# A change to a kernel

A Trainium2 kernel in Tile. Each change is traced through the code before it is run; then its result is given, and at the end why.

## The inputs

From the reference program:

~~~python
D_MODEL = 1024
BATCH = 1
SEQ = 512
DEPTH = 1
CTX_LEN = 256
GRID_W = 64
N_MOD = 6
EPS = 1e-6
MASK_VALUE = -1e30
CONV_W = 512
CONV_K = 3
HG_HEADS = 4
HG_DK = 128
HG_DV = 128
HG_WK = HG_HEADS * HG_DK
HG_WV = HG_HEADS * HG_DV
HG_CHUNK = 64
NA_HEADS = 8
NA_HD = 64
NA_W = NA_HEADS * NA_HD
WIN_R = 8
WIN_C = 16
QB_C = 16
KB_C = WIN_C + QB_C
N_EXPERTS = 16
CAP_FACTOR = 2
F_EXPERT = 2048
IN_WIDTHS = (CONV_W, CONV_W, CONV_W, HG_WK, HG_WV, HG_WK, HG_WK, HG_WV, NA_W, NA_W, NA_W, D_MODEL, D_MODEL, D_MODEL)
N_IN = sum(IN_WIDTHS)
IN_SPLITS = tuple(sum(IN_WIDTHS[:i + 1]) for i in range(len(IN_WIDTHS) - 1))
kernel_name = 'hybrid_conv_hgrn2_natten_ecmoe_dit'
_drawn_inputs = setup_inputs
def setup_inputs(seed: int = 0) -> dict:
    key = jax.random.key(seed)
    ks = jax.random.split(key, 24)
    D = D_MODEL
    def nrm(k, shape, s):
        return jax.random.normal(k, shape, jnp.float32) * s
    return {
        'x': nrm(ks[0], (BATCH, SEQ, D), 1.0),
        'c': nrm(ks[1], (BATCH, D), 1.0),
        'ctx': nrm(ks[2], (BATCH, CTX_LEN, D), 1.0),
        'c_ctx': nrm(ks[3], (D,), 1.0),
        'w_mod': nrm(ks[4], (DEPTH, D, N_MOD * D), 0.5 * D ** -0.5),
        'b_mod': nrm(ks[5], (DEPTH, N_MOD * D), 0.02),
        'norm1': 1.0 + nrm(ks[6], (DEPTH, D), 0.02),
        'w_in': nrm(ks[7], (DEPTH, D, N_IN), D ** -0.5),
        'conv_w': nrm(ks[8], (DEPTH, CONV_K, CONV_W), CONV_K ** -0.5),
        'hg_lb_logits': nrm(ks[9], (DEPTH, 2, HG_WK), 1.0),
        'hg_norm': 1.0 + nrm(ks[10], (DEPTH, HG_DV), 0.02),
        'na_q_norm': 1.0 + nrm(ks[11], (DEPTH, NA_HD), 0.02),
        'na_k_norm': 1.0 + nrm(ks[12], (DEPTH, NA_HD), 0.02),
        'na_rpb': nrm(ks[13], (DEPTH, NA_HEADS, 2 * WIN_R - 1, 2 * WIN_C - 1), 0.02),
        'w_br_a': nrm(ks[14], (DEPTH, CONV_W, D), CONV_W ** -0.5),
        'w_br_b': nrm(ks[15], (DEPTH, HG_WV, D), HG_WV ** -0.5),
        'w_br_c': nrm(ks[16], (DEPTH, NA_W, D), NA_W ** -0.5),
        'w_out': nrm(ks[17], (DEPTH, D, D), D ** -0.5),
        'norm2': 1.0 + nrm(ks[18], (DEPTH, D), 0.02),
        'w_router': nrm(ks[19], (DEPTH, D, N_EXPERTS), D ** -0.5),
        'w_e_gate': nrm(ks[20], (DEPTH, N_EXPERTS, D, F_EXPERT), D ** -0.5),
        'w_e_up': nrm(ks[21], (DEPTH, N_EXPERTS, D, F_EXPERT), D ** -0.5),
        'w_e_down': nrm(ks[22], (DEPTH, N_EXPERTS, F_EXPERT, D), F_EXPERT ** -0.5),
    }
def setup_inputs(seed=0):
    import zlib
    import numpy as np
    out = dict(_drawn_inputs(seed))
    spreads = {}
    factors = {'ctx': 13.239,
     'b_mod': 2.716,
     'norm1': 6.904,
     'hg_norm': 64.0,
     'na_q_norm': 64.0,
     'na_k_norm': 64.0,
     'na_rpb': 64.0,
     'norm2': 50.122,
     'c_ctx': 4.175}
    for name, (base, spread) in spreads.items():
        noise = np.random.default_rng([zlib.crc32(name.encode()), seed]).standard_normal(out[name].shape)
        drawn = base * np.exp(spread * noise) if base else spread * noise
        out[name] = jnp.asarray(drawn.astype(out[name].dtype))
    for name, factor in factors.items():
        out[name] = (out[name] * factor).astype(out[name].dtype)
    return out
~~~

## The kernel

This version passes the check below. Parts that the changes do not touch are left out, as marked.

~~~python
from contextlib import ExitStack
import numpy as np
import concourse.bass as bass
import concourse.tile as tile
from concourse import mybir
from concourse.masks import make_identity
from concourse._compat import with_exitstack
F32 = mybir.dt.float32
F32R = mybir.dt.float32r
U8 = mybir.dt.uint8
U32 = mybir.dt.uint32
AF = mybir.ActivationFunctionType
# ... lines 13 to 15 left out
D = 1024
T = 512
TC = 256
KT = D // 128
# ... lines 20 to 29 left out
NA_ = 20
NY = 16
def chunk_columns():
    off = {}
    o = 0
    for name, w in (("ab", 512), ("ac", 512), ("au", 512), ("hq", 512), ("hi", 512), ("ff", 512), ("fb", 512),
# ... lines 36 to 40 left out
    seq += [("hq", 0), ("hg", 0), ("hi", 0), ("hi", 1), ("hi", 2), ("hi", 3), ("ff", 0), ("fb", 0)]
    for h in range(1, HEADS):
        seq += [("ff", h), ("fb", h), ("hq", h), ("hg", h)]
# ... lines 44 to 56 left out
def bias_index():
    qr, qc = np.divmod(np.arange(128), 16)
    blk, rest = np.divmod(np.arange(256), 64)
    kr, kc = np.divmod(rest, 8)
# ... lines 61 to 86 left out
def layout(inp):
    a = {k: np.asarray(v) for k, v in inp.items()}
    f = np.float32
    kt = lambda v: v.reshape(KT, 128).T
# ... lines 91 to 93 left out
    out["cc"] = np.stack([kt(a["c"][0]), kt(a["c_ctx"])], axis=2)
    out["w_mod"] = a["w_mod"][0]
# ... lines 96 to 102 left out
    out["w_in"] = w.reshape(KT, 128, 34, 256).transpose(2, 1, 0, 3).reshape(34, 128, KT * 256)
    wb = np.stack([a["w_br_a"][0], a["w_br_b"][0], a["w_br_c"][0]])
    out["w_br"] = wb.reshape(3, 4, 128, 8, 128).transpose(3, 2, 0, 1, 4).reshape(8, 128, 12 * 128)
    out["w_out"] = a["w_out"][0].reshape(KT, 128, 4, 256).transpose(2, 1, 0, 3).reshape(4, 128, KT * 256)
    out["w_router"] = a["w_router"][0].reshape(KT, 128, NE).transpose(1, 0, 2).reshape(128, KT * NE)
    rp = np.concatenate([a["na_rpb"][0].reshape(NAH, 15 * 31), np.full((NAH, 1), NEG, f)], axis=1)
    out["bias"] = rp[:, bias_index().reshape(-1)].reshape(NAH, 128, 768)
# ... lines 110 to 129 left out
def mixer_moe(ctx: ExitStack, tc: tile.TileContext, a, out):
    nc = tc.nc
    V, S, G, PE, SP = nc.vector, nc.scalar, nc.gpsimd, nc.tensor, nc.sync
    def pool(name, bufs=1, side="left", **k):
        p = tc.tile_pool(name=name, bufs=bufs, side=side, **k)
        return p, p.__enter__()
    psum = ctx.enter_context(tc.tile_pool(name="psum", bufs=1, space=PSUM))
    pbufs = {"pj": 3, "hg": 2, "tp": 1, "acc": 2}
    def bank(tag):
        return psum.tile([128, 512], F32, tag=tag, name=tag, bufs=pbufs[tag])
    per = ctx.enter_context(tc.tile_pool(name="per", bufs=1, side="left"))
    str_ = ctx.enter_context(tc.tile_pool(name="stream", bufs=1, side="left", reuse_waits="tile"))
    p3, genb = pool("genb", side="left", reuse_waits="tile")
    p2, gen = pool("gen", side="right", reuse_waits="tile")
    order = tc.manual_schedule()
    order.__enter__()
    def g512(dt=F32):
        return gen.tile([128, 512], dt, tag="g", name="g", bufs=NA_)
    def y512(dt=F32):
        return genb.tile([128, 512], dt, tag="y", name="y", bufs=NY)
    def t16(tag, dt=F32):
        return str_.tile([128, 4096], dt, tag=tag, name=tag, bufs={"A": 2, "W": 3, "C": 1}[tag])
    def small(shape, name, dt=F32):
        return per.tile(shape, dt, name=name)
    def weave(fg, bg):
        total = sum(c for c, _ in fg)
        done, n = 0.0, 0
        for c, f in fg:
            f()
            done += c
            while n < len(bg) and (n + 1) * total <= done * len(bg) + 1e-6:
                if bg[n] is not None:
                    bg[n]()
                n += 1
        for f in bg[n:]:
            if f is not None:
                f()
    xt = [[y512() for _ in range(2)] for _ in range(6)]
    def load_x(i):
        src = a["x"][i * 128:(i + 1) * 128] if i < 4 else a["ctx"][(i - 4) * 128:(i - 3) * 128]
        for hf in range(2):
            SP.dma_start(out=xt[i][hf], in_=src[:, hf * 512:(hf + 1) * 512])
    cc = small([128, KT, 2], "cc")
    SP.dma_start(out=cc, in_=a["cc"])
# ... lines 174 to 176 left out
    SP.dma_start(out=vecs, in_=a["vecs"])
    consts = small([128, 7, 128], "consts")
    wr_sb = small([128, KT, NE], "wr_sb")
    ones, sel0, sel32, sel64, sel96, tri = [consts[:, i] for i in range(1, 7)]
    zsel = [consts[:, 0, 32 * i:32 * i + 32] for i in range(3)]
    esel = small([128, 3, 128], "esel", F32R)
    def bias_row(g):
        t = g512()
        SP.dma_start(out=t, in_=bass.AP(tensor=a["b_mod"].tensor, offset=a["b_mod"].offset + g * 2048,
                                        ap=[[512, 4], [0, 32], [1, 512]]))
        return t
    wm0 = []
    def load_mod0(k):
        if k % 2 == 0:
            t = (per.tile([128, 4096], F32, tag="acc", name="wm", bufs=1) if k == 6 else
                 t16(("A", "A", "C")[k // 2]))
            wmt.append(t.rearrange("p (u c) -> p u c", u=2))
        wm = wmt[-1][:, k % 2]
        SP.dma_start(out=wm, in_=a["w_mod"][k * 128:(k + 1) * 128, 0:2048])
        wm0.append(wm)
    wmt = []
    for k in range(8):
        if k == 6:
            brow0 = bias_row(0)
        load_mod0(k)
    ident = small([128, 128], "ident")
    make_identity(nc, ident)
    cs = g512()[:, 0:256].rearrange("p (k c) -> p k c", c=32)
# ... lines 205 to 211 stand in the diff
        V.tensor_tensor(b, v, r, op=ALU.mult)
        V.scalar_tensor_tensor(b, b, -0.5, r, op0=ALU.mult, op1=ALU.mult)
        V.scalar_tensor_tensor(r, b, 1.5, r, op0=ALU.add, op1=ALU.mult)
    ssq = small([128, 6, 2], "ssq")
    v1 = small([128, 6], "v1")
    sd1, r1, b1 = small([128, 6], "sd1"), small([128, 6], "r1"), small([128, 6], "b1")
    xT, xcT = [None] * 8, [None] * 4
    def stats(i):
        for hf in range(2):
            dump = g512()
            S.activation(dump, xt[i][hf], AF.Square, accum_out=ssq[:, i, hf:hf + 1])
    def scales(lo, hi):
        sl = slice(lo, hi)
        V.tensor_tensor(v1[:, sl], ssq[:, sl, 0], ssq[:, sl, 1], op=ALU.add)
        V.tensor_scalar(v1[:, sl], v1[:, sl], 1.0 / D, EPS, op0=ALU.mult, op1=ALU.add)
        rsqrt_newton(v1[:, sl], sd1[:, sl], r1[:, sl], b1[:, sl])
        for hf in range(2):
            for i in range(lo, hi):
                V.tensor_scalar(xt[i][hf], xt[i][hf], r1[:, i:i + 1], None, op0=ALU.mult)
    for i in range(4):
        stats(i)
    scales(0, 4)
    for hf in range(2):
        for kk in range(4):
            pt = bank("pj")
# ... lines 237 to 241 left out
    def ctx_rows(i):
        def f():
            hf, k2 = divmod(i, 2)
            pt = bank("tp")
            for u in range(2):
                for v in range(2):
                    PE.transpose(pt[:, 256 * u + 128 * v:256 * u + 128 * v + 128],
                                 xt[4 + v][hf][:, 256 * k2 + 128 * u:256 * k2 + 128 * u + 128], ident)
            xcT[i] = g512()
            (S.copy if i % 2 else V.tensor_copy)(xcT[i], pt)
# ... lines 252 to 255 left out
    V.tensor_tensor(lbe, lbl, lbl, op=ALU.subtract)
# ... lines 257 to 259 left out
    V.tensor_tensor(lbe, lbe, lbr, op=ALU.mult)
    lb = small([128, 8], "lb")
    V.tensor_tensor(lb, lbe, lbe, op=ALU.subtract)
    olb = small([128, 8], "olb")
    V.tensor_scalar(olb, lb, -1.0, 1.0, op0=ALU.mult, op1=ALU.add)
    nolb = small([128, 8], "nolb")
    V.tensor_scalar(nolb, lb, 1.0, None, op0=ALU.subtract)
    qn8 = small([128, 1], "qn8")
    V.tensor_scalar(qn8, qnw, 0.125, None, op0=ALU.mult)
    def mod_mm(pm, k, wm):
        for j in range(4):
            PE.matmul(pm[32 * j:32 * j + 32], cs[:, k], wm[j], start=(k == 0), stop=(k == KT - 1))
    def mod_rows(pm, brow, keep=False):
        mr = small([128, 512], "mod_r") if keep else g512()
        V.tensor_tensor(mr, pm, brow, op=ALU.add)
        return mr
    def mod_cols(g, mr):
        pt = bank("tp")
# ... lines 278 to 283 left out
    for c in range(22):
        stream.append((a["w_in"][c], 2048))
    c = 22
    for dt in range(KT):
        while 2 * (c - 22) < 3 * dt + 3:
            stream.append((a["w_in"][c], 2048))
            c += 1
        stream.append((a["w_br"][dt], 1536))
    for q in range(4):
        stream.append((a["w_out"][q], 2048))
    raws, parts = {}, {}
    wtiles = []
    def load_item(n):
        if n < len(stream) and n not in raws:
            src, w = stream[n]
            if not wtiles:
                wtiles.append(t16("W").rearrange("p (u c) -> p u c", u=2))
            raws[n] = wtiles[0][:, n % 2]
            SP.dma_start(out=raws[n][:, :w], in_=src)
    def split_item(n):
# ... lines 304 to 306 left out
        def piece(p):
            def f():
                if p == 0:
                    while len(wtiles) < 3:
                        wtiles.append(t16("W", F32R).rearrange("p (u c) -> p u c", u=2))
                    parts[n] = [t[:, n % 2] for t in wtiles[1:]]
                hi, lo = parts[n]
                sl = slice(w * p, w * p + w)
                S.copy(hi[:, sl], raws[n][:, sl])
                V.tensor_tensor(lo[:, sl], raws[n][:, sl], hi[:, sl].bitcast(F32), op=ALU.subtract)
            return f
        return [piece(p) for p in range(4)]
    pm = bank("acc")
# ... lines 320 to 323 left out
    SP.dma_start(out=consts, in_=a["consts"][:, 0:896].rearrange("p (a b) -> p a b", b=128))
    for k in range(KT):
        mod_mm(pm, k, [wm0[k][:, 512 * j:512 * j + 512] for j in range(4)])
    mod0 = mod_cols(0, mod_rows(pm, brow0))
    ga1 = small([128, KT, 2], "ga1")
    V.scalar_tensor_tensor(ga1, mod0[:, 8:16], 1.0, norm1.unsqueeze(2).broadcast_to([128, KT, 2]),
                           op0=ALU.add, op1=ALU.mult)
    hT = [t16("A", F32R).rearrange("p (k t) -> p k t", k=KT) for _ in range(2)]
    hC_ = t16("C", F32R).rearrange("p (v k t) -> p v k t", v=2, k=KT)
# ... lines 333 to 335 left out
    def modulate(k):
        g_, b_ = ga1[:, k, 0:1], mod0[:, k, 0:1]
        hx[k] = g512()
        V.tensor_scalar(hx[k], xT[k], g_, b_, op0=ALU.mult, op1=ALU.add)
        S.activation(hT[0][:, k], xT[k], AF.Identity, scale=g_, bias=b_)
# ... lines 341 to 343 left out
    for k in range(KT):
        if k + 1 < KT:
            modulate(k + 1)
        (G if k % 2 else V).tensor_tensor(hT[1][:, k], hx.pop(k), hT[0][:, k].bitcast(F32), op=ALU.subtract)
# ... lines 348 to 352 left out
    def modulate_ctx(k):
        def f():
            src = xcT[k // 2][:, 256 * (k % 2):256 * (k % 2) + 256]
            V.tensor_scalar(src, src, ga1[:, k, 1:2], mod0[:, k, 1:2], op0=ALU.mult, op1=ALU.add)
            S.copy(hC[0][:, k], src)
            G.tensor_tensor(hC[1][:, k], src, hC[0][:, k].bitcast(F32), op=ALU.subtract)
        return f
    ctx_bg = [None] * 9 + [ctx_rows(i) for i in range(4)]
    ctx_bg += [modulate_ctx(k) for k in range(KT)]
    PASSES = ((0, 0), (0, 1), (1, 0))
    def use_item(n, blocks):
        todo = split_item(n + 1)
        steps = []
        flat = [st for b in blocks for st in b]
        at = {int(p * len(flat) / 6): p for p in range(4)}
        for i, (c, f) in enumerate(flat):
            def g(i=i, f=f):
                if i == 0:
                    load_item(n + 1)
                    load_item(n + 2)
                f()
                if i in at and at[i] < len(todo):
                    todo[at[i]]()
            steps.append((c, g))
        return steps
    def w3(n):
        return [t.rearrange("p (k c) -> p k c", k=KT) for t in parts[n]]
    LAG = 2
    def proj(n, b, evac, with_ctx=False):
        st = {}
        def mm(dst, src, k):
            w = w3(n)
            for p, (wi, xi) in enumerate(PASSES):
                PE.matmul(dst, w[wi][:, k, 128 * b:128 * b + 128], src[xi][:, k], start=(k == 0 and p == 0),
                          stop=(k == KT - 1 and p == 2))
        def step(k):
            def f():
                if k == 0:
                    st["l"] = bank("pj")
                mm(st["l"], hT, k)
                if with_ctx:
                    for c in range(k - LAG, k - LAG + 1) if k < KT - 1 else range(k - LAG, KT):
                        if c == 0:
                            st["c"] = bank("pj")[:, :256]
                        if c >= 0:
                            mm(st["c"], hC, c)
                if k == KT - 1:
                    evac(st["l"], st["c"]) if with_ctx else evac(st["l"])
            return f
# ... lines 402 to 425 stand in the diff
            mods["c", g] = mod_cols(g, mods["r", g])
        return f
    def mod_5():
        ga2 = small([128, KT], "ga2")
        V.scalar_tensor_tensor(ga2, mods["c", 2][:, 0:8, 0], 1.0, norm2, op0=ALU.add, op1=ALU.mult)
        mods["ga2"] = ga2
        mods["gb2"] = mods["c", 1][:, 8:16, 0]
    masks = small([128, 7, 128], "masks", U8)
    def load_masks():
        et = g512()
        SP.dma_start(out=et[:, 0:384], in_=a["consts"][:, 896:1280])
        G.tensor_copy(esel.rearrange("p a b -> p (a b)"), et[:, 0:384])
        mflat = masks.rearrange("p l c -> p (l c)")
        for n in range(2):
            mt_ = g512()
# ... lines 441 to 447 stand in the diff
        steps = []
        for i2 in range(3):
            st = {}
            for u in range(2):
                for kh in range(4):
                    def f(i2=i2, u=u, kh=kh, st=st):
                        if u == 0 and kh == 0:
                            st["p"] = bank("pj")
                        w = w3(1 + n)
                        i = 2 * i2 + u
                        src = hT if i < 4 else hC
                        ts = slice(128 * (i % 4), 128 * (i % 4) + 128)
                        for k in (2 * kh, 2 * kh + 1):
                            for p, (wi, xi) in enumerate(PASSES):
                                PE.matmul(st["p"][:, 256 * u:256 * u + 256], src[xi][:, k, ts], w[wi][:, k],
                                          start=(k == 0 and p == 0), stop=(k == KT - 1 and p == 2))
                        if u == 1 and kh == 3:
                            S.copy(hv_t[:, 2 * i2:2 * i2 + 2, 256 * n:256 * n + 256],
                                   st["p"].rearrange("p (u c) -> p u c", u=2))
                    steps.append((0.65, f))
        return steps
    yv = [[None] * 4 for _ in range(3)]
    def split_y(br, i, full):
        hi, lo = y512(F32R), y512(F32R)
        S.copy(hi, full)
        V.tensor_tensor(lo, full, hi.bitcast(F32), op=ALU.subtract)
        yv[br][i] = (hi, lo)
    class Norms:
        def __init__(self, count):
            self.left, self.seen = count, set()
        def sums(self, t, g, kind, cols=slice(0, 512)):
            def f():
                if not self.seen:
                    self.p = bank("acc")
                self.left -= 1
                PE.matmul(self.p[32 * g:32 * g + 32], zsel[kind], t(), start=(g not in self.seen), stop=(self.left == 0),
                          skip_group_check=True)
                self.seen.add(g)
            return f
        def chain(self):
            def b0():
                self.v, self.r, self.t = g512(), g512(), g512()
                V.tensor_scalar(self.v, self.p, 1.0 / 64, EPS, op0=ALU.mult, op1=ALU.add)
            def b1():
                S.activation(self.r, self.v, AF.Ln)
                S.activation(self.r, self.r, AF.Exp, scale=-0.5)
            def b2():
                V.tensor_tensor(self.t, self.v, self.r, op=ALU.mult)
                V.scalar_tensor_tensor(self.t, self.t, -0.5, self.r, op0=ALU.mult, op1=ALU.mult)
                V.scalar_tensor_tensor(self.r, self.t, 1.5, self.r, op0=ALU.add, op1=ALU.mult)
                del self.v, self.t, self.p
            def b3():
                self.s, hi = g512(F32R), g512(F32R)
                S.copy(hi, self.r)
                V.scalar_tensor_tensor(self.s, hi.bitcast(F32), consts[:, 0, 96:97], self.r, op0=ALU.mult, op1=ALU.add)
                del self.r
            return [b0, b1, b2, b3]
        def spread(self, g, kind):
            pb = bank("tp")
# ... lines 507 to 514 left out
    def head_proj(h):
        x = {"K": [], "T0": [], "Q": [], "st": []}
        n0 = 2 + 2 * h
        def ev_f(d):
            def f(pl, pc):
# ... lines 520 to 524 left out
                k0, t0 = y512(), y512()
# ... lines 526 to 529 left out
                V.tensor_scalar(t0, t0, olb[:, li], lb[:, li], op0=ALU.mult, op1=ALU.add)
                V.tensor_scalar(kc[:, cs_], tcx[:, cs_], 1.0, nolb[:, li], op0=ALU.subtract, op1=ALU.mult)
                V.tensor_scalar(tcx[:, cs_], tcx[:, cs_], olb[:, li], lb[:, li], op0=ALU.mult, op1=ALU.add)
                x["K"].append(k0)
                x["T0"].append(t0)
                src, off, n = tcx, 256 * d, 256
                woff = 256 * d
                for m in LEVELS + (128,):
                    tv = src[:, off:off + n].rearrange("p (b h) -> p b h", h=2)
                    kv = halves(kc, m, 256 * d, 256)[:, :, d, :]
                    G.tensor_tensor(kv, kv, tv[:, :, 1 - d:2 - d].broadcast_to([128, 128 // m, m]), op=ALU.mult)
                    if m < 128:
                        G.tensor_tensor(tcw[:, woff:woff + n // 2], tv[:, :, 0], tv[:, :, 1], op=ALU.mult)
# ... lines 543 to 553 left out
        def queries():
            q = x["q"]
            ks = x["ks"] = g512()
            V.tensor_tensor(ks, x["K"][0], x["K"][1], op=ALU.add)
            for d in range(2):
                qd = g512()
                V.tensor_tensor(qd, q, x["T0"][d], op=ALU.mult)
                x["Q"].append(qd)
# ... lines 562 to 570 left out
        return x, use_item(n0, [proj(n0, d, ev_f(d), True) for d in range(2)]), use_item(nq_, qg)
    def head_steps(h, x):
        hs = slice(128 * h, 128 * h + 128)
        ops = []
        def diag():
            pd = bank("hg")
# ... lines 577 to 584 left out
        ops.append(diag)
# ... lines 586 to 593 left out
            def f():
                m = LEVELS[l]
                sh = [128, 256 // m, m]
                for d in range(2):
                    src, off, n = x["tl"][d]
                    tv = src[:, off:off + n].rearrange("p (b h) -> p b h", h=2)
                    wo = x["wo"][d]
                    kv = halves(x["K"][d], m)[:, :, d]
                    qv = halves(x["Q"][d], m)[:, :, 1 - d]
                    V.tensor_tensor(kv, kv, tv[:, :, 1 - d:2 - d].broadcast_to(sh), op=ALU.mult)
                    V.tensor_tensor(qv, qv, tv[:, :, d:d + 1].broadcast_to(sh), op=ALU.mult)
                    V.tensor_tensor(x["TW"][d][:, wo:wo + n // 2], tv[:, :, 0], tv[:, :, 1], op=ALU.mult)
                    x["tl"][d] = (x["TW"][d], wo, n // 2)
                    x["wo"][d] += n // 2
                if l + 1 < len(LEVELS):
                    copies(l + 1)
            return f
        def level(l):
            def f():
                kk, qq = x.pop(("c", l))
                pl = bank("hg")
                for i in range(4):
                    sl = slice(128 * i, 128 * i + 128)
                    PE.matmul(pl[:, sl], kk[:, sl], qq[:, sl], start=True, stop=True)
                V.copy_predicated(x["A"].rearrange("p (i t) -> p i t", i=4),
                                  masks[:, l:l + 1].broadcast_to([128, 4, 128]),
                                  pl.rearrange("p (i t) -> p i t", i=4))
            return f
        def ctx_keys():
            pkc = bank("tp")
# ... lines 624 to 627 left out
        ops.append(update(0))
        for l in range(len(LEVELS)):
            if l + 1 < len(LEVELS):
                ops.append(update(l + 1))
            ops.append(level(l))
            if l == 4:
                ops.append(ctx_keys)
        ORD = ((0, 1, 2, 3), (3, 2, 1, 0))
        def key_rows(d):
            def f():
                od = ORD[d]
                pk = bank("tp")
                for i in od[:3]:
                    PE.transpose(pk[:, 128 * i:128 * i + 128], x["K"][d][:, 128 * i:128 * i + 128], ident)
                kT = x["kT", d] = g512()
                lo3 = 128 * min(od[:3])
                S.copy(kT[:, lo3:lo3 + 384], pk[:, lo3:lo3 + 384])
            return f
        def states(d):
            def f():
                od = ORD[d]
                kT = x["kT", d]
                pS = bank("hg")
# ... lines 651 to 653 left out
                for n, i in enumerate(od[:3]):
# ... lines 655 to 668 left out
            def f():
                if i == 0:
                    x["po"] = bank("acc")
                po = x["po"]
                sl = slice(128 * i, 128 * i + 128)
                PE.matmul(po[:, sl], hv[i][:, hs], x["A"][:, sl], start=True, stop=False)
                PE.matmul(po[:, sl], x["st"][0][:, sl], x["Q"][0][:, sl], start=False, stop=False)
                PE.matmul(po[:, sl], x["st"][1][:, sl], x["Q"][1][:, sl], start=False, stop=True)
                if i == 3:
                    x["o"], x["sq"] = g512(), g512()
                    S.activation(x["o"], po, AF.Copy, scale=128.0 ** -0.5)
                    S.activation(x["sq"], po, AF.Square, scale=128.0 ** -0.5)
# ... lines 681 to 685 left out
        core, ops = ops, [None, gate, None, nrm_q.sums(lambda: x.pop("sq"), h, 2)]
# ... lines 687 to 689 left out
        V.tensor_tensor(y, y, nrm_q.spread(h, 2), op=ALU.mult)
# ... lines 691 to 699 left out
        def f(pq):
            nq.append(g512())
            S.copy(perm_q(nq[i]), nat_q(pq))
            sq["q", i] = g512()
            S.activation(perm_q(sq["q", i]), nat_q(pq), AF.Square)
        return f
    def ev_k(i):
        def f(pl, pc):
            if i % 2 == 0:
                nkc.append(g512())
                sq["c", i // 2] = g512()
            cs_ = slice(256 * (i % 2), 256 * (i % 2) + 256)
            kc = nkc[i // 2][:, cs_]
            V.tensor_copy(kc, pc)
            V.tensor_tensor(sq["c", i // 2][:, cs_], kc, kc, op=ALU.mult)
            nk.append(g512())
            S.copy(perm_k(nk[i]), nat_k(pl))
            sq["k", i] = g512()
            S.activation(perm_k(sq["k", i]), nat_k(pl), AF.Square)
# ... lines 719 to 721 left out
        def f(pl, pc):
            t, t2 = g512(), g512()
            S.copy(perm_k(t), nat_k(pl))
            V.tensor_copy(t2[:, :256], pc)
            nv["t", i] = (t, t2)
        return f
    def v_rows(i):
        def f(part):
            def g():
                t, t2 = nv["t", i]
                chs = slice(128 * i, 128 * i + 128)
                pt = bank("tp")
                if part < 2:
                    us = range(4) if part == 0 else range(4, 7)
                    for n, u in enumerate(us):
# ... lines 737 to 748 left out
    def att_load(hp):
        for t in range(3):
            b_ = gen.tile([128, 2, 256], F32, tag="bias", name="bias", bufs=4)
            SP.dma_start(out=b_, in_=a["bias"][2 * hp:2 * hp + 2, :, 256 * t:256 * t + 256].rearrange("u p k -> p u k"))
            ast["b", hp, t] = b_
    def att_scores(n):
        def f():
            hp, cb = au[n]
            if cb == 3 and hp < 3:
                att_load(hp + 1)
            rs = [slice(64 * u, 64 * u + 64) for u in range(2)]
            ps = [bank("hg") for _ in range(2)]
            qs = nq[hp][:, 128 * cb:128 * cb + 128]
            for c, keys in enumerate((nk[hp][:, 64 * KB0[cb]:64 * KB0[cb] + 256],
                                      nkc[hp // 2][:, 256 * (hp % 2):256 * (hp % 2) + 256])):
                for u in range(2):
                    PE.matmul(ps[u][:, 256 * c:256 * c + 256], qs[rs[u]], keys[rs[u]], start=True, stop=True)
            for u in range(2):
                st_ = gen.tile([128, 4], F32, tag="st", name="st", bufs=4)
                V.tensor_tensor(ps[u][:, 0:256], ps[u][:, 0:256], ast["b", hp, BTYPE[cb]][:, u], op=ALU.add)
                V.tensor_reduce(st_[:, 0:1], ps[u], axis=AX.X, op=ALU.max, negate=True)
                ast["s", n, u] = (ps[u], st_)
        return f
    def att_exp(n):
        def f():
            for u in range(2):
                ps, st_ = ast.pop(("s", n, u))
                p = g512()
                S.activation(p, ps, AF.Exp, bias=st_[:, 0:1], accum_out=st_[:, 1:2])
                ast["p", n, u] = (p, st_)
        return f
    def att_scale(n):
        def f():
            for u in range(2):
                p, st_ = ast["p", n, u]
                V.reciprocal(st_[:, 2:3], st_[:, 1:2])
                V.tensor_scalar(p, p, st_[:, 2:3], None, op0=ALU.mult)
        return f
    def att_turn(n, u):
        def f():
            p, _ = ast["p", n, u]
            pt = bank("tp")
            for c in range(4):
                PE.transpose(pt[:, 128 * c:128 * c + 128], p[:, 128 * c:128 * c + 128], ident)
            pT = g512()
            S.copy(pT, pt)
            ast["t", n, u] = pT
            del ast["p", n, u]
        return f
    def att_values(n):
        def f():
            hp, cb = au[n]
            pT = [ast.pop(("t", n, u)) for u in range(2)]
            if cb == 0:
                ast["o"] = bank("acc")
# ... lines 804 to 823 left out
        def f(p):
            cst["c", i] = g512()
            S.copy(cst["c", i], p)
        return f
    def ev_u(i):
        def f(pu):
            v = cst.pop(("c", i))
            V.tensor_tensor(v, v, pu, op=ALU.mult)
            y = cst["y", i] = g512()
            t3 = [cw[:, 3 * i + n:3 * i + n + 1] for n in range(3)]
            V.tensor_scalar(y, v, t3[1], None, op0=ALU.mult)
            V.scalar_tensor_tensor(y[:, 1:512], v[:, 0:511], t3[0], y[:, 1:512], op0=ALU.mult, op1=ALU.add)
            V.scalar_tensor_tensor(y[:, 0:511], v[:, 1:512], t3[2], y[:, 0:511], op0=ALU.mult, op1=ALU.add)
        return f
    def ev_b(i):
        def f(pb):
            y = cst.pop(("y", i))
            V.tensor_tensor(y, y, pb, op=ALU.mult)
            split_y(0, i, y)
        return f
    mm = [None] * KT
# ... lines 845 to 847 left out
    for dt in range(KT):
        while 2 * (c - 22) < 3 * dt + 3:
# ... lines 850 to 855 left out
    def ev_gate(n, raw):
        def f(pg):
            s_ = g512()
            S.activation(s_, pg, AF.Copy if raw else AF.Sigmoid)
            sgs[n] = s_
        return f
    def gate_item(c, raw=False):
        n = item_of["g", c]
        return use_item(n, [proj(n, b, ev_gate(2 * c + b, raw)) for b in range(2)])
    hm = []
    def merge_item(dt):
        n = item_of["b", dt]
        blocks = []
        for br in range(3):
            st = {}
            def step(k, br=br, st=st):
                def f():
                    wb = [t[:, :1536].rearrange("p (k c) -> p k c", k=12) for t in parts[n]]
                    if k == 0:
                        st["p"] = bank("pj")
                    for p, (wi, xi) in enumerate(PASSES):
                        PE.matmul(st["p"], wb[wi][:, 4 * br + k], yv[br][k][xi], start=(k == 0 and p == 0),
                                  stop=(k == 3 and p == 2))
                    if k == 3:
                        sg = sgs[3 * dt + br]
                        V.tensor_tensor(sg, sg, st["p"], op=ALU.mult)
                        if br == 2:
                            s0, s1, s2 = [sgs.pop(3 * dt + i) for i in range(3)]
                            G.tensor_tensor(s0, s0, s1, op=ALU.add)
                            V.tensor_tensor(s0, s0, s2, op=ALU.add)
# ... lines 886 to 888 left out
                            mm[dt] = (hi, lo)
                return f
            blocks.append([(0.65, step(k)) for k in range(4)])
        return use_item(n, blocks)
    chunks = [(n, 512 if n >= 24 * NE - 8 else 1024) for n in range(24 * NE)]
    RING = ["A"] * 2 + ["B"] * 2 + ["W"] * 3 + ["C", "D"]
    ring, rtiles = {"n": 0}, []
    ringB, ringD = [], []
    def ring_load():
        n = ring["n"]
        if n >= len(chunks):
            return
        ring["n"] += 1
        if len(rtiles) < len(RING) and n % 2 == 0:
            tag = RING[n // 2]
            pl = {"B": ringB, "D": ringD}.get(tag)
            t = pl[0].tile([128, 4096], F32, tag=tag, name=tag, bufs={"B": 2, "D": 1}[tag]) if pl else t16(tag)
            rtiles.append(t.rearrange("p (u c) -> p u c", u=2))
        src, w = a["w_exp"][n], chunks[n][1]
        t = rtiles[n // 2 % len(RING)][:, n % 2]
        if n == len(chunks) - 1:
            for k0, k1 in ((0, 2), (2, 3), (3, 4)):
                SP.dma_start(out=t[:, w * k0:w * k1], in_=src[:, w * k0:w * k1])
# ... lines 912 to 922 stand in the diff
        res, ops = [], list(ops)
        for i, f in enumerate(core):
            res.append(f)
            if i % every == every - 1 and ops:
                res.append(ops.pop(0))
        return res + ops
    for h in range(1, HEADS):
# ... lines 930 to 936 stand in the diff
        for i, st in enumerate(fg):
            while ops and ops[0][0] <= i:
                res.append(ops.pop(0)[1:])
            res.append(st)
        return res + [o[1:] for o in ops]
    get = lambda *k: lambda: sq.pop(k)
    fgq = []
    for c in range(2):
        fgq += use_item(10 + c, [proj(10 + c, b, ev_q(2 * c + b)) for b in range(2)])
    ops = [(19, 0.43, nrm_q.sums(get("q", i), i, 0)) for i in range(2)]
    core, nrest = head_steps(3, xs[3])
# ... lines 948 to 954 stand in the diff
    for i in range(4):
        ops += [(13 + 4 * i, 0.22, lambda i=i: nrm_q.apply(nq[i], i, 0, qn8)), (15 + 4 * i, 0.22, lambda i=i: readout(i))]
    ops += [(14, 0.4, nrm_k.sums(get("k", i), i, 0)) for i in range(2)]
    weave(insert(fgk, ops), [])
    nv["lat"] = per.tile([128, 8, 512], F32, tag="acc", name="nvl", bufs=1)
    nvc = gen.tile([128, 2, 512], F32, tag="nvc", name="nvc", bufs=1)
    nv["ctx"] = nvc
    fgv = []
    for c in range(2):
        fgv += use_item(14 + c, [proj(14 + c, b, ev_v(2 * c + b), True) for b in range(2)])
    ops = [(3, 0.4, nrm_k.sums(get(*k), k[1], int(k[0] == "c"))) for k in (("k", 2), ("c", 0), ("k", 3), ("c", 1))]
    ops += [(p, 0.01, f) for p, f in zip((5, 7, 10, 13), nrm_k.chain())]
    ap = [(nk[0], 0, 0), (nkc[0], 0, 1), (nk[1], 1, 0), (nk[2], 2, 0), (nkc[1], 1, 1), (nk[3], 3, 0)]
    ops += [(16 + 2 * n, 0.22, lambda t=t, g=g, kind=kind: nrm_k.apply(t, g, kind, knw)) for n, (t, g, kind) in enumerate(ap)]
    for i in range(3):
        ops += [(8 * i + 11 + n, 0.5, f) for n, f in enumerate(v_rows(i))]
    weave(insert(fgv, ops), [])
    att_load(0)
    fg = []
    for pr in range(2):
        for i in (2 * pr, 2 * pr + 1):
            n = 16 + 3 * pr + (i % 2)
            fg += use_item(n, [proj(n, 0, ev_c(i)), proj(n, 1, ev_u(i))])
        n = 18 + 3 * pr
        fg += use_item(n, [proj(n, u, ev_b(2 * pr + u)) for u in range(2)])
    for c in range(2):
        fg += gate_item(c, True)
    fg = insert(fg, [(3 + n, 0.5, f) for n, f in enumerate(v_rows(3))])
    weave(fg, att_bg)
# ... lines 984 to 988 left out
    acc = per.tile([128, 4, 1024], F32, tag="acc", name="acc", bufs=1)
    for dt in range(KT):
        while 2 * c < 3 * dt + 3:
            weave(gate_item(c), [])
            c += 1
        if dt == 4:
            SP.dma_start(out=acc, in_=a["x"].rearrange("(t p) d -> p t d", p=128))
        weave(merge_item(dt), [])
    p3.__exit__(None, None, None)
    ringB.append(ctx.enter_context(tc.tile_pool(name="ringB", bufs=1, side="left", reuse_waits="tile")))
    ga2, gb2 = mods["ga2"], mods["gb2"]
    m2b = [g512(), g512()]
    lg_bias = small([128, NE], "lg_bias")
    plg = bank("acc")
    def residual_scale(u):
        def f():
            pm = bank("tp")
            PE.matmul(pm, (sel0, sel32)[u], mods["r", 1], start=True, stop=True)
            S.copy(m2b[u], pm)
        return f
    def router_bias(h):
        def f():
            gbb = mods["gbb"] = g512()
            V.tensor_copy(gbb.rearrange("p (k c) -> p k c", k=4),
                          gb2[:, 4 * h:4 * h + 4].unsqueeze(2).broadcast_to([128, 4, 128]))
        def f2():
            gbb = mods.pop("gbb")
            for k in range(4 * h, 4 * h + 4):
                PE.matmul(plg[:, 64:80], gbb[:, 128 * (k % 4):128 * (k % 4) + 128], wr_sb[:, k], start=(k == 0),
                          stop=(k == KT - 1))
        return [f, None, f2]
    def router_scale():
        V.tensor_copy(lg_bias, plg[:, 64:80])
        V.tensor_tensor(wr_sb, wr_sb, ga2.unsqueeze(2).broadcast_to([128, KT, NE]), op=ALU.mult)
    out_bg = [residual_scale(0), None, residual_scale(1)] + router_bias(0) + router_bias(1) + [router_scale]
    ssq2 = small([128, 4, 4], "ssq2")
    def out_steps(q):
        n = n_out + q
        steps = []
        for i2 in range(2):
            st = {}
            for u in range(2):
                for kh in range(4):
                    def f(i2=i2, u=u, kh=kh, st=st):
                        if u == 0 and kh == 0:
                            st["p"] = bank("pj")
                        w = w3(n)
                        ts = slice(128 * (2 * i2 + u), 128 * (2 * i2 + u) + 128)
                        for k in (2 * kh, 2 * kh + 1):
                            for p, (mi, wi) in enumerate(PASSES):
                                PE.matmul(st["p"][:, 256 * u:256 * u + 256], mm[k][mi][:, ts], w[wi][:, k],
                                          start=(k == 0 and p == 0), stop=(k == KT - 1 and p == 2))
                        if u == 1 and kh == 3:
# ... lines 1042 to 1046 left out
                            av = acc[:, 2 * i2:2 * i2 + 2, 256 * q:256 * q + 256]
                            V.tensor_tensor(av, av, t3, op=ALU.add)
                            for v in range(2):
                                dump = g512()
                                S.activation(dump[:, :256], acc[:, 2 * i2 + v, 256 * q:256 * q + 256], AF.Square,
                                             accum_out=ssq2[:, 2 * i2 + v, q:q + 1])
                    steps.append((0.65, f))
        return use_item(n, [steps])
    def router_steps(q):
        st = {}
        def tr(k):
            def f():
                pt = bank("hg")
                for i in range(4):
                    PE.transpose(pt[:, 128 * i:128 * i + 128], acc[:, i, 128 * k:128 * k + 128], ident)
                st[k] = g512()
                (S.copy if k in (1, 3, 5) else V.tensor_copy)(st[k], pt)
            return f
        def lgt(k):
            def f():
                for i in range(4):
                    PE.matmul(plg[:, 16 * i:16 * i + 16], st[k][:, 128 * i:128 * i + 128], wr_sb[:, k],
                              start=(k == 0 and i == 0), stop=(k == KT - 1), skip_group_check=True)
# ... lines 1070 to 1074 left out
    for q in range(3):
        weave(out_steps(q), [ring_load, ring_load] + (router_steps(q - 1) if q else out_bg))
    steps = router_steps(2)
    weave(out_steps(3), [ring_load, ring_load] + steps[:2] + [warm_sqrt] + steps[2:3])
# ... lines 1079 to 1081 left out
    wk = ctx.enter_context(tc.tile_pool(name="wk", bufs=2, side="right", reuse_waits="tile"))
    xn = wk.tile([128, 4, D], F32, name="xn", bufs=1)
    ringD.append(ctx.enter_context(tc.tile_pool(name="ringD", bufs=1, side="right", reuse_waits="tile")))
# ... lines 1085 to 1087 left out
    V.tensor_reduce(v2, ssq2, axis=AX.X, op=ALU.add)
    V.tensor_scalar(v2, v2, 1.0 / D, EPS, op0=ALU.mult, op1=ALU.add)
# ... lines 1090 to 1092 left out
    lg = wk.tile([128, 4, NE], F32, name="lg", bufs=1)
    mx = small([128, 4], "mx")
    pl3 = plg[:, 0:64].rearrange("p (i e) -> p i e", i=4)
    V.tensor_tensor(lg, pl3, r2.unsqueeze(2).broadcast_to([128, 4, NE]), op=ALU.mult)
    V.tensor_tensor(lg, lg, lg_bias.unsqueeze(1).broadcast_to([128, 4, NE]), op=ALU.add)
    V.tensor_reduce(mx, lg, axis=AX.X, op=ALU.max)
    V.tensor_tensor(lg, lg, mx.unsqueeze(2).broadcast_to([128, 4, NE]), op=ALU.subtract)
    S.activation(lg, lg, AF.Exp)
    zs = small([128, 4], "zs")
    V.tensor_reduce(zs, lg, axis=AX.X, op=ALU.add)
    V.reciprocal(zs, zs)
    V.tensor_tensor(lg, lg, zs.unsqueeze(2).broadcast_to([128, 4, NE]), op=ALU.mult)
    paf = bank("tp")
# ... lines 1106 to 1108 left out
    slot = wk.tile([128, CAP], F32, name="slot", bufs=1)
    G.iota(slot, pattern=[[1, CAP]], base=1, channel_multiplier=0, allow_small_or_imprecise_dtypes=True)
    for i in range(4):
        S.activation(xn[:, i], acc[:, i], AF.Copy, scale=r2[:, i:i + 1])
# ... lines 1113 to 1116 left out
    mod5 = wk.tile([128, D], F32, name="mod5", bufs=1)
    for u, sl_ in enumerate((sel64, sel96)):
        pm = bank("hg")
        PE.matmul(pm, sl_, mods["r", 2], start=True, stop=True)
        S.copy(mod5[:, 512 * u:512 * u + 512], pm)
    S.activation(warm, consts[:, 0, 1:2], AF.Silu)
    pm = bank("pj")
# ... lines 1124 to 1127 left out
    pt = bank("tp")
    for i in range(4):
        PE.transpose(pt[:, NE * i:NE * i + NE], aff[:, 128 * i:128 * i + 128], ident[:NE, :NE])
    sel = wk.tile([128, 4 * NE], F32, name="sel", bufs=1)
    V.tensor_scalar(sel, pt[:, :4 * NE], -1.0, None, op0=ALU.is_equal)
    pc = bank("acc")
    PE.matmul(pc[:, :4 * NE], tri, sel, start=True, stop=False, skip_group_check=True)
    for i in range(1, 4):
        PE.matmul(pc[:, NE * i:4 * NE], ones, sel[:, :4 * NE - NE * i], start=False, stop=(i == 3),
                  skip_group_check=True)
    keep_warm(1)
    pos = wk.tile([128, 4, NE], F32, name="pos", bufs=1)
    V.tensor_tensor(pos.rearrange("p i e -> p (i e)"), sel, pc[:, :4 * NE], op=ALU.mult)
    xps = {}
    def chosen(pr):
        def first():
# ... lines 1144 to 1148 left out
            xps[pr] = wk.tile([128, KT, 128], F32, tag="xe", name="xe", bufs=1)
        def part(q):
            def f():
                if q == 0:
                    first()
                ot, t = est["ot"], xps[pr]
                px = bank("hg")
                for k in range(2):
                    kk = 2 * q + k
                    for i in range(4):
                        PE.matmul(px[:, 128 * k:128 * k + 128], xn[:, i, 128 * kk:128 * kk + 128],
                                  ot[:, 128 * i:128 * i + 128], start=(i == 0), stop=(i == 3))
                k0, k1 = 2 * q, 2 * q + 1
                V.tensor_scalar(t[:, k0], px[:, 0:128], ga2[:, k0:k0 + 1], gb2[:, k0:k0 + 1], op0=ALU.mult, op1=ALU.add)
                S.activation(t[:, k1], px[:, 128:256], AF.Identity, scale=ga2[:, k1:k1 + 1], bias=gb2[:, k1:k1 + 1])
                if q == 3:
                    del est["ot"]
# ... lines 1166 to 1231 left out
        def f():
            oht, ye = est["c"]
            for u in range(2):
                pc = bank("hg")
                PE.matmul(pc, oht[64 * u:64 * u + 64, 128 * i:128 * i + 128], ye[64 * u:64 * u + 64],
                          start=True, stop=True)
                av = acc[:, i, 512 * u:512 * u + 512]
                V.tensor_tensor(av, av, pc, op=ALU.add)
            if i == 3:
                del est["c"]
# ... lines 1242 to 1306 left out
~~~

## The check

Each version is built for the chip and then run in the instruction-level simulator with its race detector on. The run must end, and the outputs must be finite and agree with the reference within bounds. A version can fail by a data race, a semaphore race, a deadlock, NaN or inf, wrong values, a read of memory that it has not written, or a refusal by the build. The simulator fills memory that was never written with NaN and refuses most reads of bytes that still belong to an earlier tile. Tile gives a tile its slot at its first write; tiles of one tag take their slots in the order in which the code first writes them, while other ready work may be reordered; a deadlock over slots is found when the kernel is built. The race detector takes semaphore waits and drains, with what follows from them, as order. Queue order serves between TensorE's matmuls and transposes, except in the row-tile case below; on another engine it does not order a compute instruction's write after an earlier compute instruction's read, whatever the distance. It also counts as data races, when nothing orders them, two engines on one PSUM bank and 32-partition quadrant, reads included; two matmuls from different row tiles of one tiling mode into one bank and quadrant; and two Pool instructions in which different Q7 cores both read or both write the same 16 partitions, the cores being counted from each operand's start partition. A wait on an engine's compute instruction covers its earlier compute instructions. Most reads of SBUF or PSUM bytes last written under another tensor's name are refused, padding included.

## Change 1, to the kernel above

~~~diff
--- before.py
+++ after.py
@@ -205,7 +205,8 @@
     V.memset(cs, 0.0)
     csg = small([128, KT, 2], "csg")
     S.activation(csg, cc, AF.Sigmoid)
-    V.tensor_tensor(cs[:, :, 0:2], cc, csg, op=ALU.mult)
+    V.tensor_tensor(csg, cc, csg, op=ALU.mult)
+    V.tensor_copy(cs[:, :, 0:2], csg)
     def rsqrt_newton(v, sd, r, b):
         S.activation(sd, v, AF.Sqrt)
         V.reciprocal(r, sd)
@@ -402,24 +403,34 @@
         cost = [0.65 + 0.32 * (0 if k < LAG else 1 if k < KT - 1 else 1 + LAG) * with_ctx for k in range(KT)]
         return [(cost[k], step(k)) for k in range(KT)]
     slabs, mods = {}, {}
+    MODS = 64
     def load_slab(s):
-        if s < 16 and s not in slabs:
-            g, k = 1 + s // KT, s % KT
-            slabs[s] = [(y512 if j < 2 else g512)() for j in range(4)]
-            for j in range(4):
-                SP.dma_start(out=slabs[s][j], in_=a["w_mod"][k * 128:(k + 1) * 128,
-                                                            g * 2048 + 512 * j:g * 2048 + 512 * j + 512])
+        if s < MODS and s not in slabs:
+            g, k, j = 1 + s // 32, s % 32 // 4, s % 4
+            slabs[s] = gen.tile([128, 2, 256], F32, tag="bias", name="slab", bufs=4).rearrange("p u k -> p (u k)")
+            SP.dma_start(out=slabs[s], in_=a["w_mod"][k * 128:(k + 1) * 128,
+                                                      g * 2048 + 512 * j:g * 2048 + 512 * j + 512])
     def mod_step(s):
         def f():
-            g, k = 1 + s // KT, s % KT
-            if k == 0:
-                mods["b"] = bias_row(g)
-                mods["p"] = bank("acc")
+            k, j = s % 32 // 4, s % 4
+            if s == 0:
+                sums = gen.tile([128, 2, 512], F32, tag="nvc", name="sums", bufs=1)
+                mods["s"] = [hv_t[:, 6], hv_t[:, 7], sums[:, 0], sums[:, 1]]
             for n in range(4):
                 load_slab(s + n)
-            mod_mm(mods["p"], k, slabs.pop(s) if k < KT else None)
-            if k == KT - 1:
-                mods["r", g] = mod_rows(mods["p"], mods["b"], g == 2)
+            if s % 32 == 24:
+                mods["b"] = bias_row(1 + s // 32)
+            acc_, w = mods["s"][j], slabs[s]
+            S.activation(w if k else acc_, w, AF.Copy, scale=csg[:, k, 0:1])
+            if k:
+                G.tensor_tensor(acc_, acc_, w, op=ALU.add)
+        return f
+    def mod_sum(g):
+        def f():
+            pm_ = bank("acc")
+            for j in range(4):
+                PE.matmul(pm_[32 * j:32 * j + 32], ones[:, 0:32], mods["s"][j], start=True, stop=True)
+            mods["r", g] = mod_rows(pm_, mods["b"], g == 2)
         return f
     def mod_end(g):
         def f():
@@ -441,7 +452,16 @@
             SP.dma_start(out=mt_[:, :448], in_=a["masks"][:, 448 * n:448 * n + 448])
             G.tensor_copy(mflat[:, 448 * n:448 * n + 448], mt_[:, :448])
         SP.dma_start(out=wr_sb, in_=a["w_router"].rearrange("p (k e) -> p k e", e=NE))
-    mod_bg = [mod_step(s) for s in range(8)] + [mod_end(1)] + [mod_step(s) for s in range(8, 16)] + [mod_end(2), mod_5]
+    mod_bg = [mod_step(s) for s in range(32)] + [None, mod_sum(1)] + [mod_step(s) for s in range(32, 64)]
+    mod_bg += [None, mod_sum(2), mod_end(1), mod_end(2), mod_5]
+    def among(ops, more):
+        res, n = [], 0
+        for i, f in enumerate(ops):
+            res.append(f)
+            while n < len(more) and (n + 1) * len(ops) <= (i + 1) * len(more):
+                res.append(more[n])
+                n += 1
+        return res + more[n:]
     hv_t = per.tile([128, 8, 512], F32, tag="acc", name="hv", bufs=1)
     hv = [hv_t[:, i] for i in range(6)]
     def value_steps(n):
@@ -912,11 +932,9 @@
         else:
             SP.dma_start(out=t, in_=src)
         ring[n] = t.rearrange("p (k f) -> p k f", f=w)
-    for s in range(2):
-        load_slab(s)
     x0, ff, fq = head_proj(0)
-    weave(fq + use_item(1, [value_steps(0)]), ctx_bg + mod_bg[:3])
-    weave(use_item(2, [value_steps(1)]) + ff, [load_masks] + mod_bg[3:])
+    weave(fq + use_item(1, [value_steps(0)]), ctx_bg)
+    weave(use_item(2, [value_steps(1)]) + ff, [load_masks] + mod_bg[:14])
     xs = [x0]
     rest = []
     def mix(core, ops, every=3):
@@ -930,7 +948,7 @@
         xh, ff, fq = head_proj(h)
         xs.append(xh)
         core, nrest = head_steps(h - 1, xs[h - 1])
-        weave(ff + fq, mix(core, rest))
+        weave(ff + fq, among(mix(core, rest), mod_bg[14 * h:14 * h + 14]))
         rest = nrest
     def insert(fg, ops):
         res, ops = [], sorted(ops, key=lambda o: o[0])
@@ -948,7 +966,7 @@
     fgk = []
     for c in range(2):
         fgk += use_item(12 + c, [proj(12 + c, b, ev_k(2 * c + b), True) for b in range(2)])
-    weave(insert(fgq, ops) + fgk[:6], mix(core, rest))
+    weave(insert(fgq, ops) + fgk[:6], among(mix(core, rest), mod_bg[56:]))
     fgk = fgk[6:]
     ops = [(3, 0.5, nrm_q.sums(get("q", 2), 2, 0)), (3, 0.3, nrm_q.sums(get("q", 3), 3, 0)), (1, 0.01, nrest[1]), (3, 0.3, nrest[3])]
     ops += [(p, 0.01, f) for p, f in zip((5, 7, 9, 11), nrm_q.chain())]
~~~

### Trace

1. The hunks in order:
 - Hunk 1: `csg` becomes cc·sigmoid(cc) in place, then columns 0:2 of `cs` are copied from it.
 - Hunk 2: slabs become 64 pieces of [128, 512] in tag "bias" of `gen` (4 slots). Four running sums sit in `hv_t[:, 6]`, `hv_t[:, 7]` and a new "nvc" tile. ScalarE scales, Pool adds, and `mod_sum` uses one "acc" bank per group.
 - Hunk 3: `mod_bg` grows to 71 entries, and `among` is new.
 - Hunk 4: the two early `load_slab` calls go, and `mod_bg[:14]` runs in the second weave.
 - Hunks 5 and 6: slices 14..55 run in the weaves for h = 1..3, and 56..70 run beside the q projections.

2. Hunk 1. `V.tensor_tensor(csg, cc, csg, op=ALU.mult)` overwrites its second input exactly, element for element, so no shifted overlap arises. `V.memset(cs, 0.0)` still precedes the copy into columns 0:2. Both are [128, 8, 2]. Later, `scale=csg[:, k, 0:1]` is a [128, 1] fp32 operand; the Trainium skill's ScalarE page allows a per-partition pointer scale. `AF.Copy` with such a scale also stands in `S.activation(xn[:, i], acc[:, i], AF.Copy, scale=r2[:, i:i + 1])`. Legal.

3. Indices of the slabs. s=0: g=1, k=0, j=0, columns 2048..2559. s=31: g=1, k=7, j=3, columns 3584..4095. s=32: g=2, k=0, j=0. s=63: g=2, k=7, j=3, columns 5632..6143, the last of 6144. `load_slab(s + n)` at s=63 asks for 64..66, which `s < MODS` refuses. Every slab is loaded exactly once.

4. Slots of "bias". Step 0 loads slabs 0..3 into four slots. Step 1 loads slab 4, which needs slab 0's slot. Slab 0 was last read by step 0's activation (k=0 writes to `acc_`). Step 5 loads slab 8 into slab 4's slot, whose last reader is step 4's Pool add. Each wait is on an instruction earlier in the code.
 Does the dictionary, which is no longer popped, hold a slot? `wmt` and `wm0` likewise keep views of "A" and "C" tiles, while `hT` and `hC_` later take those slots, so Python references do not decide a release. The bias tiles of `att_load(0)` come after the fgv weave, well after step 63. This closes.

5. Running sums. For k=0, `S.activation(w if k else acc_, w, ...)` writes the whole of `acc_`, so each sum is written before any read. For k=1..7 the slab is scaled in place and `G.tensor_tensor(acc_, acc_, w, op=ALU.add)` adds it. All operands are SBUF fp32 [128, 512] from partition 0. Each Q7 core therefore stays on its own partitions, and the skill's warning about another core's writes does not bite.
 At s=32..35 the sums are overwritten. `mod_sum(1)` is entry 33 and step 32 is entry 34, so the PE reads are traced first, and Tile's tracking supplies the WAR waits.

6. Does anyone else own `hv_t[:, 6]` or `hv_t[:, 7]`? The value copies write `2 * i2:2 * i2 + 2` with i2 ≤ 2, so rows 0..5, and `hv` lists `range(6)`. `hv_t` shares the "acc" tag of `per`. The earlier "wm" tile is done after group 0. "nvl" is created after the q and k weaves, and its rows are filled by `v_rows` later still; the last read of the sums is in the q weave. "nvc" is identical in shape, [128, 2, 512], and its next tile is also created after the k weave. Both pass in code order.

7. The mathematics. Previously row 32j of the bank held Σ silu(c)·w for piece j and row 32j+1 the context's value. Now `ones[:, 0:32]` (from `ones, sel0, ...`) sums over the 128 partitions and gives the same latent value in all 32 rows. Context values for groups 1 and 2 would be wrong, but the printed consumers take index 0: `mods["c", 2][:, 0:8, 0]` and `mods["c", 1][:, 8:16, 0]`. `sel0`, `sel32`, `sel64` and `sel96` pick out pieces from `mods["r", g]`. Their contents are not printed; the names and the previous mix of rows in a block (latent, context, bias only) require a pick of the latent row. The values agree up to fp32 rounding.

8. Bias rows. `s % 32 == 24` occurs at s=24 and s=56, giving `bias_row(1)` and `bias_row(2)`. `mods["b"]` is read at entry 33 before s=56 (entry 58) replaces it. Correct.

9. "acc" banks, two of them. `mod_sum` fills and evacuates its bank in one step, but could it fall while both others are held? `nrm_q` takes one at head 0's `nrm_q.sums`, the fourth entry of `rest`, and keeps it until its chain. A readout holds the other from i=0 to i=3.
 Visible core operations: diag, update(0), six more updates, seven levels and `ctx_keys` make 16 (seven taken from the masks' 7 rows). Key rows, states and four readouts make about 24; the appending lines are left out. With four `rest` entries there are about 28.
 - `mod_sum(1)` is item 5 of 14, placed after operation 12. The first norm sum comes only after core 12, operation 16, so a bank is free.
 - `mod_sum(2)` is item 11 of 15: 12·28 ≤ (i+1)·15 gives operation 23. Readout 0 of head 3 would be operation 25. In general, with C core operations and the readouts last, the sum comes at ceil(0.8C + 3.2) and the readout at C+1, so it precedes for every C ≥ 16.
 Head 2's readout bank was already drained to `x["o"]` and `x["sq"]` in the previous weave. On this count no third bank is needed.

10. `mod_sum` matmuls write quadrants 32j, with K=128 in the same full row tile, and each has `start=True, stop=True`. The zero region is per bank × quadrant, so the four do not clear one another. `mod_rows` then reads all 128 rows, all written.

11. "g" slots, 20. Old slabs took two g tiles each; these go, and `cs` ends earlier. `mods["r", 1]` was held throughout the head weaves before, and now starts only in h=2. The extra is `mods["b"]`: in h=1 it stands where `r` stood before. For a moment at `mod_sum(1)` both live. From entry 58 to 67 in the q weave there is one more than before.
 Would that close a cycle? It would need a passing peak of exactly 20 in that window. The allocations of copies, gates and head tiles are left out, so the total cannot be formed. This remains the open risk, as a deadlock.

12. `mod_end(1)` and `mod_end(2)` use "tp" inside one step, and `key_rows` fills and copies its "tp" bank inside one step as well. `mod_5` follows both, so `ga2` and `gb2` exist before the router. `among` passes None entries on, which `weave` skips. Slices 0..13, 14..55 and 56..70 cover all 71 entries. The y slots are only relieved.

13. Forecast. Indices, sums, slots of "bias" and "nvc", and readers all close. The riskiest new access is `pm_ = bank("acc")` in the q weave beside the norm bank; it closes by the placement `(n + 1) * len(ops) <= (i + 1) * len(more)`, ahead of the head's readout. The remaining danger is the extra g tile there, possible but not shown. A pass is the likelier result.

Verdict before the run: it passes the check (chance of passing: 72 in 100).

### Result

The version read memory that it had not written, or went out of bounds.

~~~text
RuntimeError: Attempt to read data for sbuf tensor C_284 (id: 64) accessed memory that's potentially conflicting with
  - C_105 (line 151, id: 25)
~~~

## Trying a fix

The message says that a read of `C_284` (id 64) touched bytes still held by `C_105` (line 151, id 25). Tag "C" has one slot: the `w_mod` tile for k=4,5, then `hC_`. So `value_steps(0)` read a column of `hC_` before `modulate_ctx` wrote it. Likely `fq` has 16 steps of 0.65, so the foreground has 40 equal steps. Entry 13+k of `ctx_bg` writes column k. With 24 background entries, floor(24·34/40)=20 precede step 34, covering columns 0..6. Dropping `mod_bg[:3]` leaves 21 entries: floor(21·34/40)=17, covering 0..3, while step 34 (i2=2, u=0, kh=2) reads 4 and 5. A repair must restore the pace. Three None entries do so exactly; moving modulation steps back would also shift the later slices. The next weave starts after every column is written.

~~~diff
--- before.py
+++ after.py
@@ -934,5 +934,5 @@
         ring[n] = t.rearrange("p (k f) -> p k f", f=w)
     x0, ff, fq = head_proj(0)
-    weave(fq + use_item(1, [value_steps(0)]), ctx_bg)
+    weave(fq + use_item(1, [value_steps(0)]), ctx_bg + [None] * 3)
     weave(use_item(2, [value_steps(1)]) + ff, [load_masks] + mod_bg[:14])
     xs = [x0]
~~~

The list again has 24 entries, so each context entry stands at the foreground step it had in the passing kernel, and columns 6 and 7 are written before step 35 reads them. The None entries allocate nothing and `weave` skips them. All modulation slices stay put. What remains is what the early stop hid: the "g" slots and "acc" banks of the head and q weaves, whose totals rest partly on left-out lines. A pass is likelier. Chance of passing: 80 in 100.

The patched version passed the check.

The run confirms that the three `None` entries cure the fault and that nothing behind it fails this check; the patched version was not run on a chip. The placeholders leave three background places of the first weave without modulation work. The 16 steps of `fq` remain a guess at left-out lines. One clause of the cause is false: moving steps back "would also shift the later slices", but slices from `mod_bg[14:28]` on could stay. Nor had the early stop hidden a deadlock over the "g" slots or "acc" banks: such a deadlock is found when the kernel is built, and the refusal of the read came from the simulator, after the build. What it could hide was, for instance, a race or wrong values later in the run.

## Why change 1 failed

The code's order decides this case: a read traced before its write does not wait for it. The order of tracing comes from `weave`, which places a background entry by its share of the list's length. Before the change, the modulation entries behind `ctx_bg` served as padding and kept `modulate_ctx` just ahead of the context reads. A chip would be harmed (not run), since those matmuls would multiply whatever the slot still held, likely modulation weights.

The trace in hindsight. No step visited the spacing of the first weave. Step 1 reported for that hunk only that "the two early `load_slab` calls go, and `mod_bg[:14]` runs in the second weave". It passed over the shortening of the first background from `ctx_bg + mod_bg[:3]` to `ctx_bg`. Step 12 then checked that the slices "cover all 71 entries", which says nothing of where the remaining entries land. Step 13 was wrong to say that the remaining danger was "the extra g tile there": the fault lay in the first weave.

The printed test `(n + 1) * total <= done * len(bg) + 1e-6` shows that position depends on the list's length, and with nothing behind it the last entry always lands after the last foreground step. `src = hT if i < 4 else hC` shows that the last eight foreground steps read what those entries write.

Step 9 applied the same kind of arithmetic to `among`, but not here. Step 11's open deadlock risk over "g" slots did not materialise: the patched version keeps the extra bias row in the same window and builds. The "acc" bank placement of step 9 likewise stands in a version that passes.

To carry over. When entries are added to or removed from a list that is spread proportionally over other work, recompute the position of every remaining entry that produces data for that work. Trailing entries may be what keeps the producers early enough.
